# A change to a kernel

A Trainium2 kernel in raw Bass. Each change is traced through the code before it is run; then its result is given, and at the end why.

## The inputs

From the reference program:

~~~python
D_MODEL = 1024
BATCH = 1
SEQ = 256
DEPTH = 2
D_MIX = D_MODEL
MLA_HEADS = 8
NOPE_DIM = 64
ROPE_DIM = 32
V_DIM = 64
QK_DIM = NOPE_DIM + ROPE_DIM
Q_RANK = 256
KV_RANK = 128
MLA_WIDTH = MLA_HEADS * V_DIM
LRU_WIDTH = D_MIX - MLA_WIDTH
LRU_BLOCKS = 8
LRU_BLOCK = LRU_WIDTH // LRU_BLOCKS
CONV_WIDTH = 4
LRU_C = 8.0
IN_SPLITS = (Q_RANK, Q_RANK + KV_RANK, Q_RANK + KV_RANK + ROPE_DIM,
             Q_RANK + KV_RANK + ROPE_DIM + LRU_WIDTH)
IN_COLS = Q_RANK + KV_RANK + ROPE_DIM + 2 * LRU_WIDTH
D_FF = 2816
N_EXPERTS = 8
TOP_K = 2
D_FF_EXPERT = 3584
N_DENSE = (DEPTH + 1) // 2
N_MOE = DEPTH // 2
ROPE_THETA = 10000.0
Q_BLOCK = 128
EPS = 1e-6
kernel_name = "hymba_mla_rglru_moe_adaln_trunk"
~~~

The reference program's inputs, by name, type and shape:

~~~text
x: float32 [1, 256, 1024]
c: float32 [1, 1024]
positions: int32 [1, 256]
w_ada: float32 [2, 2, 1024, 3072]
b_ada: float32 [2, 2, 3072]
norm_gain: float32 [2, 2, 1024]
w_in: float32 [2, 1024, 1440]
latent_gain: float32 [2, 384]
w_q_up: float32 [2, 256, 768]
w_kv_up: float32 [2, 128, 1024]
q_gain: float32 [2, 96]
k_gain: float32 [2, 96]
conv_w: float32 [2, 4, 512]
conv_b: float32 [2, 512]
w_a: float32 [2, 8, 64, 64]
b_a: float32 [2, 512]
w_x: float32 [2, 8, 64, 64]
b_x: float32 [2, 512]
lru_lambda: float32 [2, 512]
out_gain: float32 [2, 1024]
w_out: float32 [2, 1024, 1024]
ffn_w_gate: float32 [1, 1024, 2816]
ffn_w_up: float32 [1, 1024, 2816]
ffn_w_down: float32 [1, 2816, 1024]
router_w: float32 [1, 1024, 8]
moe_w_gate: float32 [1, 8, 1024, 3584]
moe_w_up: float32 [1, 8, 1024, 3584]
moe_w_down: float32 [1, 8, 3584, 1024]
~~~

## The kernel

This version passes the check below. Parts that the changes do not touch are left out, as marked.

~~~python
from contextlib import ExitStack
import numpy as np
import concourse.bass as bass
from concourse import mybir
from concourse.alu_op_type import AluOpType as ALU
F32 = mybir.dt.float32
F32R = mybir.dt.float32r
I32 = mybir.dt.int32
U32 = mybir.dt.uint32
ACT = mybir.ActivationFunctionType
AX = mybir.AxisListType.X
P = 128
# ... lines 13 to 19 left out
SPLITS = 3
# ... lines 21 to 25 left out
def trunk(nc, x_in, c_in, pos_in, w_ada, b_ada, norm_gain, w_in, latent_gain, w_q_up, w_kv_up, q_gain, k_gain,
          conv_w, conv_b, w_a, b_a, w_x, b_x, lru_lambda, out_gain, w_out, ffn_gate, ffn_up, ffn_down,
          router_w, moe_gate, moe_up, moe_down, out):
    _, SEQ, D = x_in.shape
# ... lines 30 to 38 left out
    HALF = ROPE // 2
# ... lines 40 to 43 left out
    NE = router_w.shape[2]
    D_FFE = moe_gate.shape[3]
    LAT = Q_RANK + KV_RANK + ROPE
    NT = SEQ // P
    KD = D // P
    LT = LRU // P
# ... lines 50 to 57 left out
    with ExitStack() as ctx:
        def sb(name, cols, dt=F32):
            return ctx.enter_context(nc.sbuf_tensor(name, [P, cols], dt))
# ... lines 61 to 65 left out
        def sem(name):
            if name not in sems:
                sems[name] = ctx.enter_context(nc.semaphore(name))
            return sems[name]
        ps = ctx.enter_context(nc.psum_tensor("ps", [P, 8, 512], F32))
        PIECE = KD * EW
        HALFP = PIECE // 2
        arena = sb("arena", SLOTS * PIECE)
        CELL = 3 * D
        CELLS = SLOTS * PIECE // CELL
# ... lines 76 to 79 left out
        F, Fr = two_views("F", 3724)
        ident = sb("ident", P)
# ... lines 82 to 84 left out
        ones = sb("ones", P)
        zero = sb("zero", 2)
        iota = sb("iota", SEQ + 1)
        colA = sb("colA", 126)
        colB = sb("colB", 96)
        adav = sb("adav", 4 * 24)[:, :].rearrange("p (a n) -> p a n", a=4)
# ... lines 91 to 94 left out
        st = sb("st", 48)
        rs = sb("rs", 48)
        mx = sb("mx", 2 * H)
        den = sb("den", 2 * H)
        mark = sb("mark", 16)
# ... lines 100 to 105 stand in the diff
        tokens, tokensr = two_views("tokens", 3 * D)
        def part(buf, at, *dims):
            n = int(np.prod(dims))
            v = buf[:, at:at + n]
            if len(dims) == 1:
                return v
            names = "abcd"[:len(dims)]
            return v.rearrange(f"p ({' '.join(names)}) -> p {' '.join(names)}",
                               **{k: d for k, d in zip(names[1:], dims[1:])})
        xn = part(F, 0, NT, D)
# ... lines 116 to 128 left out
        wbd = part(work, 2560, 2, LT, P)
# ... lines 130 to 161 left out
        hnat = part(F, 0, NT, D)
        e_tg = part(F, 2048, EW)
        e_hid = part(F, 2560, EW)
        fTs_last = part(Fr, 2048, 2, EFT * P)
        sel = part(F, 3072, NT, P)
        swTr = part(Fr, 3328, NT * P)
# ... lines 168 to 175 stand in the diff
        gacc = lq.rearrange("p i n -> p (i n)")
        ynat = hT[:, 0:KD // 2, :].rearrange("p k n -> p (k n)")
        moe_gate_acc = part(tokens, 2 * D, D)
        moe_gate_bias = tokens[0:1, 0:D]
        gate_row = hT[:, KD // 2:KD, :].rearrange("p k n -> p (k n)")
# ... lines 181 to 186 left out
        SPLIT0, TOKENS = CELLS, CELLS + 2 * SPLITS * HALFP // CELL
        def place(cell, cols):
            if cell < CELLS:
                return arena[:, cell * CELL:cell * CELL + cols]
            if cell < TOKENS:
                return split[:, (cell - SPLIT0) * CELL:(cell - SPLIT0) * CELL + cols]
            return tokens[:, 0:cols]
# ... lines 194 to 198 left out
        fills = [("ada", 0, k, c, []) for k, c in enumerate(SS0)]
        fills += [("win", 0, 0, SPLIT0, [])]
        fills += [("gate", 0, i, None, []) for i in range(7)]
        fills += [("win", 0, 1, SPLIT0 + 1, [])]
        fills += [("ada", 1, 0, TOKENS, [("ada_row", 4)]), ("ada", 1, 1, 0, [])]
# ... lines 204 to 213 stand in the diff
                ((0, 3, 1, 0), (3, 3, 2, 0), (6, 2, 0, 0)))
        STEPS = [("gate", 0, k) for k in range(KD)] + [("ada", 1, k) for k in range(KD)]
        STEPS += [("gate", 1, k) for k in range(KD)] + [("ada", 2, k) for k in range(KD)]
        STEPS += [("ada", 3, k) for k in range(KD)]
        step = {name: n + 1 for n, name in enumerate(STEPS)}
# ... lines 219 to 248 left out
        pieces = [("g", 0), ("u", 0)]
# ... lines 250 to 259 left out
        for kind, a, i, cell, _ in fills:
# ... lines 261 to 263 left out
        for kind, a, i, cell, _ in late:
# ... lines 265 to 273 left out
            eng.wait_ge(late_sem(cell) if (kind, a) == ("ada", 2) else fill_sem(cell), value)
# ... lines 275 to 285 left out
        def gate_piece(a, i):
            k0, n, cell, at = GATE[a][i]
            return (part(place(cell, CELL)[:, at:at + n * D], 0, n, D),
                    w_ada[0, a, k0 * P:(k0 + n) * P, 2 * D:].rearrange("(k p) n -> p k n", p=P))
        def unit(kind, c):
            at = (WORK0 + 2 * (c % 3)) * CELL + "gud".index(kind) * HALFP
            return arena[:, at:at + HALFP]
        TABLE = 2 * NE + 1
        COUNT = 2 * TABLE
# ... lines 295 to 299 left out
        def piece_half(j):
            j = j % HP
            at = piece_slot(j // 2) * PIECE + (j % 2) * HALFP
            return arena[:, at:at + HALFP]
        def bank2(b, n=2):
            return ps[:, b:b + n, :].rearrange("p b n -> p (b n)")
# ... lines 306 to 311 stand in the diff
        rec_ms = (7, 16)
        block = ctx.enter_context(nc.Block())
        @block.sync
        def _(sp):
            sp.dma_start(x[:, :, :], x_in[0].rearrange("(t p) d -> p t d", p=P)).then_inc(sem("x_in"), 16)
            def piece(i, e):
                kind, c = pieces[i]
                at = piece_slot(i) * PIECE
# ... lines 320 to 323 left out
                else:
                    w = moe_gate if kind == "g" else moe_up
                    src = w[0, es, :, c * EW:(c + 1) * EW].rearrange("e (k p) f -> p (e k) f", p=P)
# ... lines 327 to 333 stand in the diff
                if kind == "moe":
# ... lines 335 to 344 left out
                if kind == "ada":
                    w = ada_cols(a)
                    sp.dma_start(place(cell, w), w_ada[a // 2, a % 2, i * P:(i + 1) * P, 0:w]).then_inc(s, 16)
# ... lines 348 to 377 left out
            sp.wait_ge(sem("meta"), 1)
            passes = sp.value_load(meta[0:1, COUNT:COUNT + 1], min_val=NE, max_val=2 * NE)
# ... lines 380 to 390 left out
        def _(pool):
            g = nc.gpsimd
            g.memset(ident[:, :], 0.0).then_inc(sem("g0"), 1)
            g.memset(ones[:, :], 1.0).then_inc(sem("g0"), 1)
# ... lines 395 to 402 left out
            g.affine_select(out=ident[:, :], in_=ident[:, :], compare_op=ALU.not_equal, fill=1.0, base=0,
                            pattern=[[-1, P]], channel_multiplier=1).then_inc(sem("consts"), 1)
            g.affine_select(out=tri, in_=tri, compare_op=ALU.is_gt, fill=0.0, base=0,
                            pattern=[[1, P]], channel_multiplier=-1).then_inc(sem("consts"), 1)
            g.affine_select(out=mask, in_=mask, compare_op=ALU.is_ge, fill=NEG, base=0,
                            pattern=[[-1, P]], channel_multiplier=1).then_inc(sem("consts"), 1)
            g.iota(iota[:, :], pattern=[[1, SEQ + 1]], base=0, channel_multiplier=0,
                   allow_small_or_imprecise_dtypes=True).then_inc(sem("consts"), 1)
            for l in range(DEPTH):
                if l:
                    pool.wait_ge(sem("ada_step"), step["ada", 3, 1])
                    pool.wait_ge(sem("xT_ps"), tile_count(2, 1))
                else:
# ... lines 416 to 426 stand in the diff
                        for name, value in waits:
# ... lines 428 to 432 left out
                        if kind == "bias":
                            g.dma_start(ffn_gate_bias, b_ada[0, 1, 2 * D:].unsqueeze(0))\
                                .then_inc(sem("late_bias_in"), 16)
# ... lines 436 to 438 left out
            pool.wait_ge(sem("ada_red"), 4)
            g.dma_start(moe_gate_bias, b_ada[1, 1, 2 * D:].unsqueeze(0)).then_inc(sem("late_bias_in"), 16)
# ... lines 441 to 448 stand in the diff
            tr = nc.tensor.transpose
            def ada_rows(k):
                w = place(wait_fill(pe, "ada", 0, k), 2 * D)
# ... lines 452 to 454 left out
                last.then_inc(sem("ada_row"), 1)
# ... lines 456 to 459 left out
            def ada_columns(acc, js, bank, last_step):
                pe.wait_ge(sem("ada_step"), last_step)
# ... lines 462 to 465 left out
            def ada_reduce(acc, n, bank, last_step):
                ada_columns(acc, range(n), bank, last_step).then_inc(sem("ada_red"), 1)
            def norm_transposes():
                for t in range(NT):
                    pe.wait_ge(sem("xn"), t + 1)
# ... lines 471 to 479 left out
                pe.wait_ge(sem("xn"), 2 * n + t + 1)
# ... lines 481 to 487 left out
            def mixer(l):
# ... lines 489 to 497 left out
                    row_columns(rowbuf, 6).then_inc(sem("ada_red"), 1)
# ... lines 499 to 502 left out
                    pe.wait_ge(sem("x_new"), 2 * NT)
# ... lines 504 to 534 left out
                        last.then_inc(sem("rec_ps"), 1)
# ... lines 536 to 546 left out
                        pe.wait_ge(sem("ada_step"), step["gate", 0, KD - 1])
                        gate_row_sums(gacc, 2)
                last.then_inc(sem("rec_ps"), 1)
# ... lines 550 to 586 left out
                for half in range(2):
                    mm(ps[:, 4 + half, :].rearrange("p (h n) -> p h n", h=4), identr[:, :], four, start=True, stop=False,
                       skip_group_check=True)
                    for h in range(4 * half, 4 * half + 4):
                        last = mm(ps[:, 4 + half, (h % 4) * P:(h % 4 + 1) * P], qT[0:QK, h, 0:P], kT[0:QK, h, 0:P],
# ... lines 592 to 598 stand in the diff
                for b in range(4):
                    bank = (6, 7, 0, 1)[b]
                    mm(ps[:, bank, :].rearrange("p (h n) -> p h n", h=2)[:, :, P:2 * P], identr[:, :], two,
                       start=True, stop=False, skip_group_check=True)
                    for h in (2 * b, 2 * b + 1):
                        last = mm(ps[:, bank, (h % 2) * SEQ:(h % 2 + 1) * SEQ], qT[0:QK, h, P:2 * P], kT[0:QK, h, :],
                                  start=False, stop=True, skip_group_check=True)
# ... lines 606 to 612 stand in the diff
                    last = tr(ps[:, 4 + h // 4, (h % 4) * P:(h % 4 + 1) * P], s0[:, h, :], ident[:, :])
                last.then_inc(sem("pT_ps"), 1)
# ... lines 615 to 644 left out
                parts = [part(place(wait_fill(pe, "wout", l, i), 3 * D), 0, 3, D) for i in range(3)]
# ... lines 646 to 663 left out
                for t in range(NT):
                    for half in range(2):
                        if t == 1 and half == 1:
                            pe.wait_ge(sem("ms"), rec_ms[l])
# ... lines 668 to 673 stand in the diff
                    mm(out_, h, xh, start=first, stop=False, skip_group_check=True)
                    mm(out_, h, xl, start=False, stop=False, skip_group_check=True)
                    return mm(out_, lo, xh, start=False, stop=last_, skip_group_check=True)
# ... lines 677 to 711 left out
            def experts():
                def logits(t):
# ... lines 714 to 716 left out
                    last.then_inc(sem("lg_ps"), 1)
                tile_transposes(3, 0)
                for i in range(SPLITS):
                    mm(ps[:, 0, 0:1], ident[:, :], zero[:, 0:1], start=True, stop=True).then_inc(sem("w_used"), 1)
# ... lines 721 to 733 left out
                pe.wait_ge(sem("chosen"), 1)
                both = rs[:, 0:NT * NE]
                first = rs[:, 0:NE].unsqueeze(1).broadcast_to([P, 2, NE])
                mm(ps[:, 2, 0:2 * NE], tri, both, start=True, stop=False, skip_group_check=True)
# ... lines 738 to 749 stand in the diff
                last_spread(passes)
            def gather(p):
                pe.wait_ge(sem("sel"), p + 1)
                for k in range(KD):
                    for t in range(NT):
                        last = mm(ps[:, 2 + k // 4, (k % 4) * P:(k % 4 + 1) * P], hnat[:, t, k * P:(k + 1) * P],
# ... lines 756 to 766 stand in the diff
                pe.wait_ge(sem("yl"), p + 1)
                pe.wait_ge(sem("hT_lo"), 2 * p + 2)
# ... lines 769 to 783 left out
            def one_pass(p):
# ... lines 785 to 790 left out
                for j in range(HP):
# ... lines 792 to 812 left out
                            last = triple(ps[:, 2 * (c % 2) + (kind == "u"), :], hTh[:, kk, :], hTl[:, kk, :],
                                          (j % SPLITS, k * EW), EW, kk == 0, kk == KD - 1)
# ... lines 815 to 827 stand in the diff
                    if j == SWT_AFTER:
# ... lines 829 to 833 left out
            tr(ps[:, 0, P:P + 96], rowsB[0:96, :], ident[0:96, 0:96]).then_inc(sem("cols_ps"), 1)
# ... lines 835 to 842 left out
        def _(act):
# ... lines 844 to 852 left out
            for at, v in ((CB, conv_b), (BA, b_a), (BX, b_x), (LM, lru_lambda)):
                act.dma_start(r[at:at + 8, :], v.rearrange("l (j p) -> (l j) p", p=P)).then_inc(s, 16)
# ... lines 855 to 858 left out
            for l in range(DEPTH):
                for i, v in enumerate((q_gain, k_gain)):
# ... lines 861 to 881 stand in the diff
                for j in range(KD // 2):
                    last = A(hT[:, j, t * P:(t + 1) * P], ps[:, tile_bank(n, t), j * P:(j + 1) * P], ACT.Identity,
                             bias=adav[:, n, j:j + 1], scale=adaA[:, n, j:j + 1])
# ... lines 885 to 899 stand in the diff
                act.wait_ge(sem("ada_row"), KD)
                A(rowbuf, ps[:, 7, :], ACT.Copy).then_inc(sem("row_sb"), 1)
                act.wait_ge(sem("xT_ps"), 1)
                act.wait_ge(sem("mod"), 1)
# ... lines 904 to 907 left out
            def mixer(l):
                norm(2 * l)
                for t in range(NT):
                    act.wait_ge(sem("cn"), 2 * l + t + 1)
                    for i, (a, b) in enumerate(((0, Q_RANK), (Q_RANK, RAW), (RAW, LAT))):
                        last = A(sq[:, t, a:b], cn[:, t, a:b], ACT.Square, scale=float((b - a) ** -0.5),
# ... lines 914 to 920 stand in the diff
                for i in range(LT):
# ... lines 922 to 924 left out
                act.wait_ge(sem("rec_ps"), 2 * l + 2)
                A(gr, bank2(0).rearrange("p (i n) -> p i n", i=LT), ACT.Copy).then_inc(sem("rec_sb"), 1)
                act.wait_ge(sem("rec_sb"), l + 1)
                A(lq, gr, ACT.Square).then_inc(sem("g_sq"), 1)
                def squares(t):
# ... lines 930 to 939 left out
                    A(v_sb[:, t, :].rearrange("p (h n) -> p h n", h=H), kv[:, :, NOPE:NOPE + V], ACT.Copy,
                      scale=rs[:, 33 + 3 * t:34 + 3 * t]).then_inc(sem("v"), 1)
# ... lines 942 to 960 left out
                def exps(n, buf, b0, keys, at, heads):
                    act.wait_ge(sem("nmax"), 3 * l + n + 1)
                    per = 512 // keys
                    for h in heads:
                        src = ps[:, b0 + (h - heads[0]) // per, (h % per) * keys:(h % per + 1) * keys]
                        last = A(buf[:, h, :], src, ACT.Exp, bias=mx[:, at + h:at + h + 1], scale=SCALE,
                                 accum_out=den[:, at + h:at + h + 1])
# ... lines 968 to 994 left out
                for t in range(NT):
                    A(part(work, (11776, 12288)[t], H * V), osb[:, t, :, :].rearrange("p h n -> p (h n)"), ACT.Square,
                      accum_out=st[:, t:t + 1]).then_inc(sem("ss_o"), 1)
# ... lines 998 to 1009 left out
                else:
                    act.wait_ge(sem("piece0_in"), 16)
                    act.wait_ge(sem("wout_done"), 12)
                    A(wh[:, 0, :], piece_half(0), ACT.Copy).then_inc(sem("w_hi"), 1)
            def dense():
                def high(n):
# ... lines 1016 to 1019 left out
                    A(wh[:, n % SPLITS, :], unit(kind, c), ACT.Copy).then_inc(sem("f_hi"), 1)
                sum_squares(1)
                for t in range(NT):
                    evacuate_tile(1, t)
                    for half, ready in enumerate(("hT_act", "hT_dve")):
                        act.wait_ge(sem(ready), tile_count(1, t))
                        A(hh[:, 4 * half:4 * half + 4, t * P:(t + 1) * P], hT[:, 4 * half:4 * half + 4, t * P:(t + 1) * P],
                          ACT.Copy).then_inc(sem("hh"), 1)
                high(1)
                high(2)
                for n, (kind, c) in enumerate(units):
                    if kind == "u":
                        act.wait_ge(sem("f_wused"), n + 1)
                        A(f_tg, ps[:, 2 * (c % 2), :], ACT.Tanh, scale=0.5).then_inc(sem("f_tanh"), 1)
                        act.wait_ge(sem("f_hid"), c + 1)
                        A(fh[:, c % 2, :], f_hid, ACT.Copy).then_inc(sem("fh"), 1)
# ... lines 1036 to 1042 stand in the diff
                for t in range(NT):
                    act.wait_ge(sem("hnat_ps"), t + 1)
# ... lines 1045 to 1051 stand in the diff
                act.wait_ge(sem("meta"), 1)
                passes = act.value_load(meta[0:1, COUNT:COUNT + 1], min_val=NE, max_val=2 * NE)
                with act.Fori(0, passes) as p:
                    one_pass(p)
            def high(p, j):
# ... lines 1057 to 1060 left out
                A(wh[:, j % SPLITS, :], piece_half(j), ACT.Copy).then_inc(sem("w_hi"), 1)
            def high_h(p):
                for half in range(2):
                    act.wait_ge(sem("gath_ps"), 2 * p + half + 1)
                    A(hTh[:, half * 4:half * 4 + 4, :].rearrange("p k n -> p (k n)"), ps[:, 2 + half, :], ACT.Copy)\
                        .then_inc(sem("hT_hi"), 1)
            def one_pass(p):
                for j in range(HP):
                    if j == 0:
                        act.wait_ge(sem("y_sb"), p + 1)
                        A(yh, ynat, ACT.Copy).then_inc(sem("yh"), 1)
# ... lines 1072 to 1094 left out
        def _(dve):
            v = nc.vector
            chain = [0]
            def link(ins):
                chain[0] += 1
                ins.then_inc(sem("dve"), 1)
                dve.wait_ge(sem("dve"), chain[0])
            roots = [0]
            def steps(kind, a, ks):
                for k in ks:
                    n = step[kind, a, k]
                    if kind == "ada":
                        w = place(wait_fill(dve, "ada", a, k), ada_cols(a))
                        acc = place((0, TOKENS, 0, TOKENS)[a], ada_cols(a))
                    else:
                        if a == 0:
                            dve.wait_ge(sem("gate_in"), 16 * len(GATE[0]))
                        else:
                            dve.wait_ge(sem("late_gate_in"), 16 * len(GATE[1]))
                        k0, _, cell, at = [g for g in GATE[a] if g[0] <= k][-1]
                        w = place(cell, CELL)[:, at + (k - k0) * D:at + (k - k0 + 1) * D]
                        acc = gacc
                    if k == 0:
                        ins = v.tensor_scalar(acc, w, cact[:, 0:1], None, ALU.mult)
                    else:
                        ins = v.scalar_tensor_tensor(out=acc, in0=w, scalar=cact[:, k:k + 1], in1=acc, op0=ALU.mult,
                                                     op1=ALU.add)
                    ins.then_inc(sem("ada_step"), 1)
                    dve.wait_ge(sem("ada_step"), n)
            def rstd(n, inv, at=0, src=None):
                roots[0] += 1
                v.tensor_scalar(st[:, at:at + n], st[:, at:at + n] if src is None else src, inv, EPS, ALU.mult, ALU.add)\
                    .then_inc(sem("ms"), 1)
                dve.wait_ge(sem("root"), roots[0])
                link(v.reciprocal(rs[:, at:at + n], rs[:, at:at + n]))
            def normalise(n, t):
                dve.wait_ge(sem("ss_n"), 2 * n + t + 1)
                rstd(1, 1.0 / D, t)
                if n == 0:
                    dve.wait_ge(sem("x_in"), 16)
                v.tensor_scalar(xn[:, t, :], x[:, t, :], rs[:, t:t + 1], None, ALU.mult).then_inc(sem("xn"), 1)
# ... lines 1136 to 1139 left out
            v.tensor_copy(colB[:, :], ps[:, 0, P:P + 96]).then_inc(sem("cols_in"), 1)
# ... lines 1141 to 1146 left out
            v.tensor_copy(mark[:, 4:5], cact[:, 0:1]).then_inc(sem("setup"), 1)
            dve.wait_ge(sem("g0"), 5)
            v.tensor_copy(cpad[:, :, 31], cact[:, :]).then_inc(sem("cpad"), 1)
# ... lines 1150 to 1156 stand in the diff
                    link(v.reciprocal(z, z))
                    link(v.tensor_tensor(z, z, m2ls[:, :], ALU.mult))
# ... lines 1159 to 1167 left out
                if i == 1:
# ... lines 1169 to 1186 left out
                    v.tensor_copy(mark[:, 5:6], cact[:, 0:1]).then_inc(sem("ang"), 1)
                if i == 2:
                    dve.wait_ge(sem("a_set"), 4)
                    v.tensor_copy(mark[:, 6:7], cact[:, 0:1]).then_inc(sem("setup"), 1)
# ... lines 1191 to 1193 left out
            def modulation(a):
                dve.wait_ge(sem("ada_red"), (1, 2, 3, 4)[a])
                n = 2 * KD
                if a == 0:
                    link(v.tensor_tensor(adav[:, 0, 0:16].rearrange("p (r i) -> p r i", r=4),
# ... lines 1199 to 1205 stand in the diff
            def gate_broadcast(a, bank):
                dve.wait_ge(sem("grow_ps"), a + 1)
                dve.wait_ge(sem("bias_in"), 16 * (a // 2 + 1))
                v.tensor_tensor(gate_home(a), bank2(bank), gate_home(a), ALU.add).then_inc(sem("gate_ok"), 1)
            def norm(n):
# ... lines 1211 to 1216 left out
                dve.wait_ge(sem("mod"), 1)
# ... lines 1218 to 1221 left out
            def evacuate_tile(n, t):
                dve.wait_ge(sem("xT_ps"), tile_count(n, t))
                dve.wait_ge(sem("mod"), n + 1)
                for j in range(KD // 2, KD):
                    last = v.tensor_scalar(hT[:, j, t * P:(t + 1) * P],
                                           ps[:, tile_bank(n, t) + 1, (j - 4) * P:(j - 3) * P],
                                           adaA[:, n, j:j + 1], adav[:, n, j:j + 1], ALU.mult, ALU.add)
                last.then_inc(sem("hT_dve"), 1)
# ... lines 1230 to 1238 left out
                    ins.then_inc(sem("x_new"), 1)
# ... lines 1240 to 1243 left out
            def rope_tables(l):
                for i in range(2):
                    g1, g2 = (gains[:, 2 * l + i:2 * l + i + 1, a:a + HALF].broadcast_to([P, NT, HALF])
# ... lines 1247 to 1258 left out
            def mixer(l):
# ... lines 1260 to 1262 left out
                rope_tables(l)
                if l == 0:
# ... lines 1265 to 1271 stand in the diff
                for t in range(NT):
                    dve.wait_ge(sem("lat_ps"), 2 * l + t + 1)
# ... lines 1274 to 1282 left out
                v.tensor_scalar(st[:, 40:46], lat, EPS, None, ALU.add).then_inc(sem("ms"), 1)
                dve.wait_ge(sem("root"), roots[0])
                v.reciprocal(rs[:, 32:38], rs[:, 40:46]).then_inc(sem("rl"), 1)
# ... lines 1286 to 1306 left out
                def heads(t):
# ... lines 1308 to 1325 left out
                    last.then_inc(sem("ms"), 1)
                    roots[0] += 1
                    dve.wait_ge(sem("root"), roots[0])
# ... lines 1329 to 1344 left out
                dve.wait_ge(sem("qkT_ps"), 4 * l + 4)
# ... lines 1346 to 1352 stand in the diff
                v.tensor_copy(PT[:, 0, :, :].rearrange("p h n -> p (h n)"), bank2(4)).then_inc(sem("pT_d"), 1)
# ... lines 1354 to 1393 left out
                def update(t, half, n, scale):
# ... lines 1395 to 1400 left out
                    if n and half:
                        ins.then_inc(sem("x_new"), 1)
# ... lines 1403 to 1405 left out
                rstd(NT, 1.0 / (H * V))
# ... lines 1407 to 1412 stand in the diff
                        .then_inc(sem("gate_ok"), 1)
# ... lines 1414 to 1423 left out
                update(0, 1, 1, rs[:, 4:5])
# ... lines 1425 to 1431 stand in the diff
                    dve.wait_ge(sem("f_hi"), n + 1)
                    v.tensor_tensor(wl[:, n % SPLITS, :], unit(*units[n]), wh[:, n % SPLITS, :].bitcast(F32),
                                    ALU.subtract).then_inc(sem("f_lo"), 1)
                def low_tokens(t):
                    ts = slice(t * P, (t + 1) * P)
                    for half in range(2):
                        hs = slice(4 * half, 4 * half + 4)
# ... lines 1439 to 1444 stand in the diff
                low(1)
                low(2)
                for n, (kind, c) in enumerate(units):
# ... lines 1448 to 1461 left out
                    if kind == "u" and c == 2:
                        steps("gate", 1, (6,))
                        dve.wait_ge(sem("late_bias_in"), 16)
                        v.tensor_tensor(gacc[0:1, :], gacc[0:1, :], ffn_gate_bias, ALU.add).then_inc(sem("gate_ok"), 1)
                        dve.wait_ge(sem("gate_ok"), 2)
                        steps("gate", 1, (7,))
# ... lines 1468 to 1474 stand in the diff
                normalise(2, 0)
                down_update(1, 1)
                normalise(2, 1)
            def experts():
# ... lines 1479 to 1483 left out
                for t in range(NT):
                    dve.wait_ge(sem("lg_ps"), t + 1)
# ... lines 1486 to 1490 left out
                link(v.tensor_tensor(one.rearrange("p t r e -> p (t r) e"),
                                     iota[:, 0:NE].unsqueeze(1).broadcast_to([P, 2 * NT, NE]),
                                     idf.rearrange("p t r -> p (t r)").unsqueeze(2).broadcast_to([P, 2 * NT, NE]),
                                     ALU.is_equal))
                chosen = rs[:, 0:NT * NE]
# ... lines 1496 to 1503 stand in the diff
                per = part(F, 2724, NE)
                inc = part(F, 2716, NE)
                v.tensor_scalar(per, ps[:, 2, 2 * NE:3 * NE], float(P), 1.0, ALU.is_gt, ALU.add)
                for t in range(NT):
                    last = v.tensor_scalar(sel[:, t, :], iota[:, 1:P + 1], posm[:, t, 0:1], None, ALU.is_equal)
                last.then_inc(sem("sel"), 1)
                dve.wait_ge(sem("sel"), 1)
# ... lines 1511 to 1528 left out
                link(v.tensor_scalar(st[:, 10:12], st[:, 8:10], 0.5, 0.5, ALU.mult, ALU.add))
                link(v.tensor_scalar(st[:, 8:10], st[:, 8:10], -0.5, 0.5, ALU.mult, ALU.add))
                for r, w in ((0, st[:, 8:10]), (1, st[:, 10:12])):
# ... lines 1532 to 1538 stand in the diff
                passes = dve.value_load(meta[0:1, COUNT:COUNT + 1], min_val=NE, max_val=2 * NE)
                with dve.Fori(0, passes) as p:
# ... lines 1541 to 1558 left out
            def select(p):
                e = dve.value_load(meta[0:1, bass.ds(p, 1)], min_val=0, max_val=NE - 1)
                second = dve.value_load(meta[0:1, bass.ds(p + TABLE, 1)], min_val=0, max_val=1)
# ... lines 1562 to 1568 stand in the diff
            def one_pass(p):
                for j in range(HP):
# ... lines 1571 to 1587 left out
                    if j in turn_after:
                        c = turn_after[j]
                        dve.wait_ge(sem("fT_hi"), p * ECHUNKS + c + 1)
# ... lines 1591 to 1596 stand in the diff
                        dve.wait_ge(sem("w_used"), (p + 1) * HP + SPLITS)
                        dve.wait_ge(sem("swT"), p + 1)
                        v.scalar_tensor_tensor(out=ynat, in0=bank2(4), scalar=w_slot, in1=gate_row, op0=ALU.mult,
# ... lines 1600 to 1624 left out
~~~

## The check

Each version is built for the chip and then run in the instruction-level simulator with its race detector on. The run must end, and the outputs must be finite and agree with the reference within bounds. A version can fail by a data race, a semaphore race, a deadlock, NaN or inf, wrong values, a read of memory that it has not written, or a refusal by the build. The simulator fills memory that was never written with NaN and refuses most reads of bytes that still belong to an earlier tile. The race detector takes semaphore waits and drains, with what follows from them, as order. Queue order serves between TensorE's matmuls and transposes, except in the row-tile case below; on another engine it does not order a compute instruction's write after an earlier compute instruction's read, whatever the distance. It also counts as data races, when nothing orders them, two engines on one PSUM bank and 32-partition quadrant, reads included; two matmuls from different row tiles of one tiling mode into one bank and quadrant; and two Pool instructions in which different Q7 cores both read or both write the same 16 partitions, the cores being counted from each operand's start partition. A wait on an engine's compute instruction covers its earlier compute instructions. Most reads of SBUF or PSUM bytes last written under another tensor's name are refused, padding included.

## Change 1, to the kernel above

~~~diff
--- before.py
+++ after.py
@@ -100,6 +100,8 @@
         posm = sb("posm", NT * NE)[:, :].rearrange("p (t e) -> p t e", t=NT)
         wts = sb("wts", NT * NE)[:, :].rearrange("p (t e) -> p t e", t=NT)
         meta = sb("meta", 2 * (2 * NE + 1) + 1, I32)
+        slot_row = sb("slot_row", 1, U32)
+        h_rows = nc.dram_tensor("h_rows", (SEQ, D), F32, kind="Internal").ap()
         split, splitr = two_views("split", 2 * SPLITS * HALFP)
         wh = splitr[:, 0:SPLITS * HALFP].rearrange("p (s n) -> p s n", s=SPLITS)
         wl = splitr[:, SPLITS * HALFP:].rearrange("p (s n) -> p s n", s=SPLITS)
@@ -168,8 +170,9 @@
         swT = swTr.bitcast(F32)
         yh = part(tokensr, 2 * KD * P, D)
         yl = part(Fr, 2048, D)
-        w_tok = rs[:, 32:34]
-        w_slot = rs[:, 34:35]
+        w_row = rs[:, 32:36].rearrange("p (t c) -> p t c", t=NT)
+        w_slot = rs[:, 36:37]
+        hrow = part(F, 0, D)
         rowbuf = part(work, 12800, 512)
         cpad = part(work, 17728, KD, 63)
         pick = part(work, 18232, 8)
@@ -204,10 +207,11 @@
         fills += [("win", 0, 2, SPLIT0 + 2, [])]
         fills += [("ada", 1, 2, 1, []), ("ada", 1, 3, 2, [])]
         fills += [("win", 0, 3, SPLIT0 + 3, [])]
+        fills += [("ada", 1, 4, 5, [("ada_row", 6)])]
         fills += [("bias", 0, 0, None, [])]
-        fills += [("ada", 1, 4, 5, [("ada_row", 6)]), ("ada", 1, 5, 6, []), ("ada", 1, 6, 8, [("ada_row", 8)]),
-                  ("ada", 1, 7, 7, [("ada_red", 1)])]
+        fills += [("ada", 1, 5, 6, [])]
         fills += [("small", 0, 0, None, [("wbd_zero", 1)])]
+        fills += [("ada", 1, 6, 0, [("ada_step", 8 + 2)]), ("ada", 1, 7, 1, [("ada_step", 8 + 3)])]
         fills += [("wout", 0, i, SPLIT0 + (0, 1, 3)[i], [("rec_ps", 2)] if i == 0 else []) for i in range(3)]
         GATE = (((0, 1, 1, 2 * D), (1, 1, 2, 2 * D), (2, 1, TOKENS, 2 * D), (3, 1, 5, 2 * D), (4, 1, 6, 2 * D),
                  (5, 1, 7, 2 * D), (6, 2, 4, 512)),
@@ -306,6 +310,7 @@
         up_done = {c: 2 * pieces.index(("u", c)) + 1 for c in range(ECHUNKS)}
         turn_after = {up_done[c] + (2 if c < ECHUNKS - 1 else 1): c for c in range(ECHUNKS)}
         GATHER_AFTER = up_done[ECHUNKS - 1]
+        ROWS_AFTER = 2 * pieces.index(("d", 3))
         SWT_AFTER = SPLIT_H_AFTER = GATHER_AFTER + 2
         assert (ECHUNKS - 1) % 2 == 0
         silu_after = {j: c for c, j in up_done.items()}
@@ -327,7 +332,7 @@
                     dst = part(arena, at, KD, EW)
                 sp.dma_start(dst, src).then_inc(sem(f"piece{piece_slot(i)}_in"), 16)
             for n, (kind, a, i, cell, waits) in enumerate(fills):
-                if n == 1:
+                if n == 3:
                     sp.wait_ge(sem("rowsA_in"), 16 * 12)
                 for name, value in waits:
                     sp.wait_ge(sem(name), value)
@@ -416,11 +421,10 @@
                     pool.wait_ge(sem("cols_in"), 1)
                     pool.wait_ge(sem("xT_ps"), 1)
                     pool.wait_ge(sem("setup"), 2)
-                g.memset(wbd[:, 0, :, :], 0.0).then_inc(sem("g2"), 1)
-                g.memset(wbd[:, 1, :, :], 0.0).then_inc(sem("g2"), 1)
+                g.memset(wbd[:, 0, :, :], 0.0).then_inc(sem("pad"), 1)
+                g.memset(wbd[:, 1, :, :], 0.0).then_inc(sem("pad"), 1)
                 g.memset(xp[:, :, 0:TAPS - 1], 0.0).then_inc(sem("pad"), 1)
-                pool.wait_ge(sem("g2"), 2 * (l + 1))
-                pool.wait_ge(sem("pad"), l + 1)
+                pool.wait_ge(sem("pad"), 3 * (l + 1))
                 g.memset(mark[:, 0:1], 0.0).then_inc(sem("wbd_zero"), 1)
                 if l == 0:
                     for kind, a, k, cell, waits in late:
@@ -441,8 +445,20 @@
             pool.wait_ge(sem("hnat_ps"), 2)
             g.memset(swT, 0.0).then_inc(sem("no_outputs"), 1)
             g.memset(ynat, 0.0).then_inc(sem("no_outputs"), 1)
-            pool.wait_ge(sem("no_outputs"), 2)
+            g.iota(w_row[:, :, 1:2], pattern=[[P, NT], [1, 1]], base=0, channel_multiplier=1,
+                   allow_small_or_imprecise_dtypes=True).then_inc(sem("no_outputs"), 1)
+            pool.wait_ge(sem("no_outputs"), 3)
             g.memset(mark[:, 3:4], 0.0).then_inc(sem("y_sb"), 1)
+            pool.wait_ge(sem("hnat"), 2)
+            g.dma_start(h_rows.rearrange("(t p) d -> p t d", p=P), hnat).then_inc(sem("late_bias_in"), 16)
+            pool.wait_ge(sem("meta"), 1)
+            pool.wait_ge(sem("late_bias_in"), 48)
+            passes = pool.value_load(meta[0:1, COUNT:COUNT + 1], min_val=NE, max_val=2 * NE)
+            with pool.Fori(0, passes) as p:
+                pool.wait_ge(sem("slot_row"), p + 1)
+                pool.value_load(meta[0:1, bass.ds(p, 1)], min_val=0, max_val=NE - 1)
+                g.indirect_dma_start(hrow, None, h_rows, bass.IndirectOffsetOnAxis(ap=slot_row[:, 0:1], axis=0))\
+                    .then_inc(sem("hrow"), 16)
         @block.tensor
         def _(pe):
             mm = nc.tensor.matmul
@@ -592,7 +608,8 @@
                                   start=False, stop=True, skip_group_check=True)
                 last.then_inc(sem("s_ps"), 1)
                 turn_qk(1)
-                ada_reduce(place(TOKENS, 3 * D), 2 * KD, 2, step["ada", 2 * l + 1, KD - 1])
+                if l == 1:
+                    ada_reduce(place(TOKENS, 3 * D), 2 * KD, 2, step["ada", 3, KD - 1])
                 pe.wait_ge(sem("qT"), 2 * l + 2)
                 pe.wait_ge(sem("kT"), 2 * l + 2)
                 two = maskr.unsqueeze(1).broadcast_to([P, 2, P])
@@ -606,7 +623,8 @@
                     if b % 2:
                         last.then_inc(sem("s_ps"), 1)
                 pe.wait_ge(sem("xr"), l + 1)
-                pe.wait_ge(sem("mod"), 2 * l + 2)
+                if l == 1:
+                    pe.wait_ge(sem("mod"), 4)
                 gates(0, range(LT))
                 pe.wait_ge(sem("p"), 3 * l + 1)
                 for h in range(H):
@@ -668,6 +686,8 @@
                         project(t, half, LT, 2 * t + half)
             def dense():
                 tile_transposes(1, 0)
+                pe.wait_ge(sem("x_new"), 1)
+                ada_reduce(place(TOKENS, 3 * D), 2 * KD, 0, step["ada", 1, KD - 1])
                 tile_transposes(1, 1)
                 def triple(out_, w, xh, xl, first, last_):
                     h, lo = (s[:, w[0], w[1]:w[1] + P] for s in (wh, wl))
@@ -738,12 +758,12 @@
                 mm(ps[:, 2, NE:3 * NE].rearrange("p (a e) -> p a e", a=2), ones[:, :], first, start=False, stop=False,
                    skip_group_check=True)
                 mm(ps[:, 2, 2 * NE:3 * NE], ones[:, :], rs[:, NE:2 * NE], start=False, stop=True, skip_group_check=True)\
-                    .then_inc(sem("rank_ps"), 1)
+                    .then_inc(sem("lg_ps"), 1)
                 pe.wait_ge(sem("hnat"), 2)
                 gather(0)
                 pe.wait_ge(sem("meta"), 1)
                 weights(0)
-                pe.wait_ge(sem("gate_row"), 1)
+                pe.wait_ge(sem("gate_row"), 2)
                 passes = pe.value_load(meta[0:1, COUNT:COUNT + 1], min_val=NE, max_val=2 * NE)
                 with pe.Fori(0, passes) as p:
                     one_pass(p)
@@ -756,11 +776,22 @@
                                   sel[:, t, :], start=(t == 0), stop=(t == NT - 1))
                     if k % 4 == 3:
                         last.then_inc(sem("gath_ps"), 1)
+            def slot_rows(p):
+                pe.wait_ge(sem("sel"), p + 1)
+                for t in range(NT):
+                    last = mm(ps[:, 7, 0:1], sel[:, t, :], w_row[:, t, 1:2], start=(t == 0), stop=(t == NT - 1))
+                last.then_inc(sem("row_ps"), 1)
+            def turn_rows(p):
+                pe.wait_ge(sem("hrow"), 16 * p)
+                for k in range(KD):
+                    last = tr(ps[:, 2 + k // 4, (k % 4) * P:(k % 4 + 1) * P], hrow[:, k * P:(k + 1) * P], ident[:, :])
+                    if k % 4 == 3:
+                        last.then_inc(sem("gath_ps"), 1)
             def weights(p):
                 for t in range(NT):
                     tr(ps[:, 7, t * P:(t + 1) * P], sel[:, t, :], ident[:, :])
                 for t in range(NT):
-                    last = mm(ps[:, 7, NT * P:NT * P + 1], sel[:, t, :], w_tok[:, t:t + 1], start=(t == 0),
+                    last = mm(ps[:, 7, NT * P:NT * P + 1], sel[:, t, :], w_row[:, t, 0:1], start=(t == 0),
                               stop=(t == NT - 1))
                 last.then_inc(sem("swT_ps"), 1)
             def spread(p):
@@ -815,13 +846,17 @@
                     last.then_inc(sem("w_used"), 1)
                     if j == 2:
                         spread(p)
+                    if j == ROWS_AFTER:
+                        slot_rows(p + 1)
                     if j == GATHER_AFTER:
-                        gather(p + 1)
+                        turn_rows(p + 1)
                     if j in turn_after:
                         c = turn_after[j]
                         pe.wait_ge(sem("e_hid"), p * ECHUNKS + c + 1)
                         if c == 1:
                             pe.wait_ge(sem("swT"), p + 1)
+                        if c == 5:
+                            pe.wait_ge(sem("slot_row"), p + 1)
                         for f in range(EFT):
                             last = tr(ps[:, 6 + c % 2, f * P:(f + 1) * P], e_hid[:, f * P:(f + 1) * P], ident[:, :])
                         last.then_inc(sem("fT_ps"), 1)
@@ -861,21 +896,27 @@
                     act.dma_start(gains[:, 2 * l + i, :], v[l:l + 1, NOPE:QK].broadcast_to([P, ROPE]))\
                         .then_inc(sem("gains_in"), 16)
             act.dma_start(rw, router_w[0].rearrange("(k p) e -> p k e", p=P)).then_inc(sem("rw_in"), 16)
+            act.wait_ge(sem("x_in"), 16)
+            for t in range(NT):
+                A(xn[:, t, :], x[:, t, :], ACT.Square, accum_out=st[:, t:t + 1]).then_inc(sem("ss_n"), 1)
             act.wait_ge(sem("cols_in"), 1)
             A(cact[:, :], colA[:, C0:C0 + KD], ACT.Tanh, scale=0.5).then_inc(sem("a_set"), 1)
             A(m2ls[:, :], colA[:, LM:LM + 8], ACT.Abs).then_inc(sem("a_set"), 1)
             act.wait_ge(sem("a_set"), 2)
             A(m2ls[:, :], m2ls[:, :], ACT.Exp, scale=-1.0).then_inc(sem("a_set"), 1)
+            roots = [0]
+            def root(n, at=0):
+                roots[0] += 1
+                act.wait_ge(sem("ms"), roots[0])
+                A(rs[:, at:at + n], st[:, at:at + n], ACT.Sqrt).then_inc(sem("root"), 1)
+            root(1, 0)
+            root(1, 1)
             act.wait_ge(sem("ang"), 1)
             A(cs.rearrange("p t i n -> p i t n"), ang, ACT.Sin).then_inc(sem("a_set"), 1)
             act.wait_ge(sem("consts"), 3)
             A(identr[:, :], ident[:, :], ACT.Copy).then_inc(sem("a_set"), 1)
             A(maskr, mask, ACT.Copy).then_inc(sem("a_set"), 1)
-            roots = [0]
-            def root(n, at=0):
-                roots[0] += 1
-                act.wait_ge(sem("ms"), roots[0])
-                A(rs[:, at:at + n], st[:, at:at + n], ACT.Sqrt).then_inc(sem("root"), 1)
+            A(mark[:, 8:9], ones[:, 0:1], ACT.Sqrt)
             def evacuate_tile(n, t):
                 act.wait_ge(sem("xT_ps"), tile_count(n, t))
                 act.wait_ge(sem("mod"), n + 1)
@@ -885,15 +926,12 @@
                 last.then_inc(sem("hT_act"), 1)
             def sum_squares(n):
                 for t in range(NT):
-                    if n:
-                        act.wait_ge(sem("x_new"), 2 * (n - 1) + t + 1)
+                    act.wait_ge(sem("x_new"), 2 * (n - 1) + t + 1)
                     A(xn[:, t, :], x[:, t, :], ACT.Square, accum_out=st[:, t:t + 1]).then_inc(sem("ss_n"), 1)
                     root(1, t)
             def norm(n):
-                if n == 0:
-                    act.wait_ge(sem("x_in"), 16)
-                sum_squares(n)
                 if n:
+                    sum_squares(n)
                     for t in range(NT):
                         evacuate_tile(n, t)
                     return
@@ -914,7 +952,7 @@
                                  accum_out=st[:, 32 + 3 * t + i:33 + 3 * t + i])
                 last.then_inc(sem("ss_l"), 1)
                 root(3 * NT, 40)
-                act.wait_ge(sem("pad"), l + 1)
+                act.wait_ge(sem("pad"), 3 * (l + 1))
                 act.wait_ge(sem("rec_ps"), 2 * l + 1)
                 A(xp[:, :, TAPS - 1:], bank2(6).rearrange("p (i n) -> p i n", i=LT), ACT.Copy).then_inc(sem("xp"), 1)
                 act.wait_ge(sem("xp"), l + 1)
@@ -1036,7 +1074,7 @@
                     if n + SPLITS < len(units):
                         high(n + SPLITS)
                 act.wait_ge(sem("grow_ps"), 2)
-                A(gacc, bank2(2), ACT.Copy).then_inc(sem("ffn_gate"), 1)
+                A(gacc, bank2(2), ACT.Copy).then_inc(sem("gate_row"), 1)
             def experts():
                 norm(3)
                 high(0, 1)
@@ -1045,7 +1083,7 @@
                     A(hnat[:, t, :], bank2(4 + 2 * t), ACT.Copy).then_inc(sem("hnat"), 1)
                 act.wait_ge(sem("grow_ps"), 4)
                 A(gate_row, bank2(0), ACT.Copy).then_inc(sem("gate_row"), 1)
-                act.wait_ge(sem("w_dif"), 1)
+                act.wait_ge(sem("chosen"), 2)
                 A(st[:, 8:10], st[:, 8:10], ACT.Tanh, scale=0.5).then_inc(sem("w_exp"), 1)
                 high_h(0)
                 high(0, 2)
@@ -1150,7 +1188,7 @@
             dve.wait_ge(sem("consts"), 1)
             v.tensor_reduce(pick, ident.rearrange("p (g r) -> p r g", g=4)[:, 0:8, :], AX, ALU.add)\
                 .then_inc(sem("cpad"), 1)
-            for i in range(4):
+            for i in (3, 0, 1, 2):
                 if i == 0:
                     z, z2, pz = st[:, 0:8], st[:, 8:16], st[:, 16:24]
                     link(v.tensor_scalar(z, m2ls[:, :], 2.0, None, ALU.add))
@@ -1199,7 +1237,7 @@
                                          ps[:, 6, 0:32].rearrange("p (i r) -> p r i", i=4)[:, 0:4, :],
                                          colB[:, 0:16].rearrange("p (r i) -> p r i", r=4), ALU.add))
                 else:
-                    link(v.tensor_tensor(adav[:, a, 0:n], ps[:, (0, 2, 0, 2)[a], 0:n], colB[:, 24 * a:24 * a + n], ALU.add))
+                    link(v.tensor_tensor(adav[:, a, 0:n], ps[:, (0, 0, 0, 2)[a], 0:n], colB[:, 24 * a:24 * a + n], ALU.add))
                 v.scalar_tensor_tensor(out=adaA[:, a, :], in0=adav[:, a, 8:16], scalar=1.0,
                                        in1=colA[:, NG + 8 * a:NG + 8 * a + 8], op0=ALU.add, op1=ALU.mult)\
                     .then_inc(sem("mod"), 1)
@@ -1265,7 +1303,7 @@
                     steps("gate", 0, range(KD))
                     steps("ada", 1, range(5))
                     gate_broadcast(0, 2)
-                    steps("ada", 1, (5, 6, 7))
+                    steps("ada", 1, (5,))
                 else:
                     gate_broadcast(2, 6)
                     steps("ada", 3, range(KD))
@@ -1346,7 +1384,8 @@
                 v.tensor_copy(kT[0:QK, :, P:2 * P], ps[0:QK, 0:2, :].rearrange("p b (h n) -> p (b h) n", h=4))\
                     .then_inc(sem("kT"), 1)
                 taps((TAPS - 1,))
-                modulation(2 * l + 1)
+                if l == 1:
+                    modulation(3)
                 row_max(1, 6, 2, SEQ, 0)
                 row_max(2, 0, 2, SEQ, 4)
                 dve.wait_ge(sem("pT_ps"), 3 * l + 1)
@@ -1407,6 +1446,8 @@
                 for t in range(NT):
                     for half in range(2):
                         update(t, half, 0, rs[:, t:t + 1])
+                    if l == 0:
+                        steps("ada", 1, (6 + t,))
                 if l == 1:
                     dve.wait_ge(sem("late_bias_in"), 32)
                     v.tensor_tensor(moe_gate_acc[0:1, :], moe_gate_acc[0:1, :], moe_gate_bias, ALU.add)\
@@ -1425,7 +1466,8 @@
                 update(1, 0, 1, rs[:, 5:6])
                 normalise(2 * l + 1, 0)
                 update(1, 1, 1, rs[:, 5:6])
-                evacuate_tile(2 * l + 1, 0)
+                if l == 1:
+                    evacuate_tile(3, 0)
                 normalise(2 * l + 1, 1)
             def dense():
                 def low(n):
@@ -1439,6 +1481,8 @@
                         dve.wait_ge(sem("hh"), 2 * t + half + 1)
                         v.tensor_tensor(hl[:, hs, ts], hT[:, hs, ts], hh[:, hs, ts].bitcast(F32), ALU.subtract)\
                             .then_inc(sem("hl"), 1)
+                modulation(1)
+                evacuate_tile(1, 0)
                 low_tokens(0)
                 evacuate_tile(1, 1)
                 low_tokens(1)
@@ -1468,7 +1512,7 @@
                     if kind == "d" and 1 <= c < 1 + KD:
                         steps("ada", 2, (c - 1,))
                 modulation(2)
-                dve.wait_ge(sem("ffn_gate"), 1)
+                dve.wait_ge(sem("gate_row"), 1)
                 down_update(0, 0)
                 down_update(0, 1)
                 down_update(1, 0)
@@ -1496,8 +1540,8 @@
                 v.tensor_tensor(chosen.rearrange("p (t e) -> p t e", t=NT), one[:, :, 0, :], one[:, :, 1, :],
                                 ALU.add).then_inc(sem("chosen"), 1)
                 v.tensor_tensor(st[:, 8:10].unsqueeze(2), top[:, :, 1:2], top[:, :, 0:1], ALU.subtract)\
-                    .then_inc(sem("w_dif"), 1)
-                dve.wait_ge(sem("rank_ps"), 1)
+                    .then_inc(sem("chosen"), 1)
+                dve.wait_ge(sem("lg_ps"), NT + 1)
                 dve.wait_ge(sem("chosen"), 1)
                 link(v.scalar_tensor_tensor(out=posm.rearrange("p t e -> p (t e)"), in0=ps[:, 2, 0:NT * NE], scalar=1.0,
                                             in1=chosen, op0=ALU.add, op1=ALU.mult))
@@ -1532,7 +1576,7 @@
                     last = v.tensor_tensor(one[:, :, r, :], one[:, :, r, :], bc(w, NE), ALU.mult)
                 link(last)
                 link(v.tensor_tensor(wts, one[:, :, 0, :], one[:, :, 1, :], ALU.add))
-                v.tensor_copy(w_tok.unsqueeze(2), wts[:, :, 0:1]).then_inc(sem("meta"), 1)
+                v.tensor_copy(w_row[:, :, 0:1], wts[:, :, 0:1]).then_inc(sem("meta"), 1)
                 low_h(0)
                 low(0, 1)
                 low(0, 2)
@@ -1562,7 +1606,7 @@
                 slots = iota[:, bass.ds(second * P + 1, P)]
                 for t in range(NT):
                     v.tensor_scalar(sel[:, t, :], slots, posm[:, t, bass.ds(e, 1)], None, ALU.is_equal)
-                v.tensor_copy(w_tok.unsqueeze(2), wts[:, :, bass.ds(e, 1)]).then_inc(sem("sel"), 1)
+                v.tensor_copy(w_row[:, :, 0:1], wts[:, :, bass.ds(e, 1)]).then_inc(sem("sel"), 1)
             def add(p, t):
                 dve.wait_ge(sem("spread_ps"), 2 * p + t + 1)
                 v.tensor_tensor(x[:, t, :], x[:, t, :], bank2(2 + 2 * t), ALU.add).then_inc(sem("x_add"), 1)
@@ -1591,6 +1635,9 @@
                         high, low_ = fT_parts(c)
                         v.tensor_tensor(low_, ps[:, 6 + c % 2, :], high.bitcast(F32), ALU.subtract)\
                             .then_inc(sem("fT_lo"), 1)
+                    if j == ROWS_AFTER + 2:
+                        dve.wait_ge(sem("row_ps"), p + 1)
+                        v.tensor_copy(slot_row[:, 0:1], ps[:, 7, 0:1]).then_inc(sem("slot_row"), 1)
                     if j == SPLIT_H_AFTER:
                         low_h(p + 1)
                     if j == HP - 1:
~~~

### Trace

1. Hunks in order.
 - `slot_row` (U32, 4 bytes a partition) and DRAM `h_rows` are added.
 - `w_tok`/`w_slot` become `w_row` = `rs[:, 32:36]` as (t, c), and `rs[:, 36:37]`; `hrow` is `F[0:D]`.
 - `fills`: `("ada", 1, 6)` and `("ada", 1, 7)` move from cells 8 and 7 to 0 and 1, behind `ada_step` 10 and 11; bias moves.
 - `ROWS_AFTER` is added, and SP's `rowsA_in` wait moves from n 1 to 3.
 - Pool: `g2` folds into `pad`; an iota into `w_row`, a store to `h_rows` and a loop of indirect gathers are added.
 - PE: `ada_reduce` for a = 1 moves from `mixer(0)`, bank 2, to `dense`, bank 0.
 - PE: `rank_ps` becomes `lg_ps`, `gate_row` is awaited at 2, and `slot_rows` (bank 7) and `turn_rows` (banks 2, 3) are added.
 - ACT: first squares and roots move ahead of the sine; a spare `Sqrt` writes `mark[:, 8:9]`; `ffn_gate` becomes `gate_row`; `w_dif` becomes `chosen`.
 - DVE: setup order is (3, 0, 1, 2); ada steps 6 and 7 go into the update loop; `modulation(1)` and `evacuate_tile(1, 0)` move into `dense`; `slot_row` is copied.

2. Merged semaphores. `pad` receives three Pool increments a layer. Pool and ACT both wait `3 * (l + 1)`, so 3 and then 6, and each value needs all three. `lg_ps` gets NT = 2 from `logits` and a third from the rank matmul, all on PE; DVE waits `NT + 1` = 3. `chosen` gets two DVE increments: PE and DVE need the first, and ACT waits 2 before `A(st[:, 8:10], ...Tanh`, so the subtraction is covered. `gate_row` reaches 1 in ACT's `dense` and 2 in `experts`; DVE waits 1 and PE 2. All match.

3. `late_bias_in`. Three Pool DMAs share it, giving 16, 32 and 48. Could the `h_rows` store help meet DVE's `wait_ge(sem("late_bias_in"), 32)`? The Trainium skill's DMA page warns that increments of two DMAs in flight on one semaphore can mix. The store waits `hnat` 2, which ACT gives after `norm(3)`. That needs the layer-1 updates, which follow DVE's wait in its queue. The store is therefore not issued before the wait passes. Pool's own 48 needs all three DMAs.

4. New operands. `indirect_dma_start(hrow, None, h_rows, ...)` runs on the Pool queue, the engine for indirect DMAs. Its index is [128, 1] U32. The iota gives `t * 128 + p`, and `h_rows` is stored as `(t p) d`, so the numbers agree. `slot_rows` sums `sel` times the row number: a slot has at most one token, so its value is 0..255. An empty slot gives row 0, a finite row whose `w_slot` is 0. Every row of `h_rows` is written (t 0 and 1, p 0..127) before Pool's wait for 48 ends.

5. First read of `w_row[:, t, 1:2]`. PE reads it in pass 0 at `ROWS_AFTER`. Pool waits `no_outputs` 3, which includes the iota, before incrementing `y_sb`. ACT waits `y_sb` for `yh`, and PE's `spread` at j = 2 waits `yl` 1. The `yl` instruction is left out, but PE must use `yh` there too. DVE writes only column 0 and `rs[:, 36:37]` is disjoint. The iota is behind `hnat_ps` 2, after the layer-1 readers of `rs[:, 32:38]`.

6. `hrow` against `hnat`. They share F columns 0..1023. Pass 0: `gather(0)` reads `hnat` on PE, then `slot_rows(1)` increments `row_ps` to 1, DVE copies `slot_row`, Pool waits `slot_row` 1 and gathers. The store's read of `hnat` ended at 48. Middle pass p = 5: Pool waits 6, which follows PE's `row_ps` 6, itself behind `turn_rows(5)` of pass 4. PE waits `hrow` 16 * 6 = 96, and Pool's sixth gather brings it to 96. Last pass: one gather and one wait, so neither is left over. The next write of `slot_row` is behind `low_h(p + 1)`, hence behind `gath_ps` and the finished gather.

7. Bank 7. Chunk c uses bank `6 + c % 2`, so c = 3 and c = 5 use bank 7. The middle of the `pieces` list is left out. `ROWS_AFTER` is the first half of `("d", 3)`, whose matmuls must have waited for the split of chunk 3, so both engines' reads of bank 7 are over. DVE copies the row at `ROWS_AFTER + 2`; PE's turn of c = 5 has `wait_ge(sem("slot_row"), p + 1)`. The `weights(p + 1)` transposes come still later. Does `slot_rows(p + 1)` wait `sel` p + 2 too early for DVE? The place of `select(p + 1)` in DVE's loop is left out, so the printed lines show no cycle but do not close it.

8. `turn_rows` writes banks 2 and 3 at `GATHER_AFTER`, exactly where `gather` wrote, with two `gath_ps` increments. Reads of those banks by c = 5 precede `e_hid` 6, awaited by PE at that chunk's turn. Transposing [128, 128] blocks of `hrow` gives feature by slot, the old layout.

9. Cells. Cell 0 held ada (1, 1), whose step is 8 + 2 = 10; cell 1 held (1, 2), step 11. Both waits equal the last reader. Gate piece 0 in cell 1 starts at 2 * D, beyond the ada columns as `GATE` is laid out. SP now blocks there ahead of `wout`, but steps 10 and 11 need only gates and earlier ada fills. `GATE[1]` reuses cells 1, 2 and 0 through `late`, whose waits are left out. Whether they cover the later steps 15 and 16 is the open point of this hunk.

10. Reordered ada steps. DVE issues 5, then 6 and 7 in the update loop for t = 0 and 1, then gate 1 in `dense`, which agrees with `STEPS`. PE's `ada_reduce` waits step 16, and `ada_red` becomes 2, the value `modulation(1)` awaits. `x_new` 1 frees the bank-0 projection of tile 0. `mod` becomes 2 before `evacuate_tile(1, *)`; ACT waits the same value. Unit matmuls into bank 0 need `hl`, after `modulation(1)`. `tile_bank` is left out, so bank 0 against `tile_transposes(1, *)` cannot be closed by number. Dropping PE's `mod` wait for l = 0 removes only the guard of the bank-2 read that moved.

11. Setup. ACT's two roots now stand before `ang`, while DVE's i == 2 waits `a_set` 4, the sine. If `normalise(0, t)` came after the loop, ACT and DVE would block each other. The loop's tail is left out, yet moving i = 3 to the front is what the new ACT order needs if that branch normalises. Then `ms` 1 and 2 come first, and `z = st[:, 0:8]` overwrites `st` only after DVE waited `root` 2. The spare `Sqrt` reads `ones` behind `consts` 3, which covers Pool's earlier memset.

12. Weighing. No printed line yields a failure. The riskiest new access is the gather into `hrow` over `hnat`, closed by `pool.wait_ge(sem("slot_row"), p + 1)` and by the wait for 48. What remains are unseen late waits for cells 0 and 1 (a data race if too low), `tile_bank`, and the place of `select`. The forecast is a pass, with a data race as the main alternative.

Verdict before the run: it passes the check (chance of passing: 66 in 100).

### Result

The version passed the check. It also gave the right result on a Trainium2 chip.

## Why change 1 passed

A near version deadlocked:

~~~text
DeadlockException: Deadlock detected!
simulate(): machine quiescent with 8 timeline(s) still parked — deadlock:
  Core 0: DVE waits for PE, PE waits for SP, SP waits for DVE.
  The program has branches, so an instruction said to be still to come may never run.
  Core 0: DVE is stuck at I-4646 (TensorScalarPtr, kernel.py:1438): wout_done (Sem130) is 0 and must be >= 1. PE I-865 (Matmult, kernel.py:667) would add 1, but comes 4 instructions after I-861, where PE is stuck; 15 more instructions would add to it.
[cut]
~~~

From that version to this one:

~~~diff
--- before.py
+++ after.py
@@ -212,7 +212,6 @@
         fills += [("ada", 1, 5, 6, [])]
         fills += [("small", 0, 0, None, [("wbd_zero", 1)])]
-        fills += [("ada", 1, 6, TOKENS - 1, [("rec_ps", 2)])]
-        fills += [("ada", 1, 7, 0, [("ada_step", 8 + 2)])]
-        fills += [("wout", 0, i, SPLIT0 + (0, 1, 3)[i], [("ada_step", 8 + 7)] if i == 2 else []) for i in range(3)]
+        fills += [("ada", 1, 6, 0, [("ada_step", 8 + 2)]), ("ada", 1, 7, 1, [("ada_step", 8 + 3)])]
+        fills += [("wout", 0, i, SPLIT0 + (0, 1, 3)[i], [("rec_ps", 2)] if i == 0 else []) for i in range(3)]
         GATE = (((0, 1, 1, 2 * D), (1, 1, 2, 2 * D), (2, 1, TOKENS, 2 * D), (3, 1, 5, 2 * D), (4, 1, 6, 2 * D),
                  (5, 1, 7, 2 * D), (6, 2, 4, 512)),
~~~

The riskiest place is the order of SP's fills around the ada steps that now run in the loop over `update`. Gate steps take 1 to 8 and `("ada", 1, k)` takes 9 + k, so k = 6 and 7 are steps 15 and 16. DVE now runs them by `steps("ada", 1, (6 + t,))`, after updates that wait for `wout_done`.

The near version put `("ada", 1, 6)` in cell `TOKENS - 1`, which is `SPLIT0 + 3`, the cell of `wout` 2. That fill therefore had to wait for `("ada_step", 8 + 7)`, step 15. Before projecting, PE takes all three fills through `wait_fill(pe, "wout", l, i)`. Hence the cycle in the message: DVE waits for PE's `wout_done`, PE for SP's fill (likely `wout` 2), SP for DVE's `ada_step`.

Here pieces 6 and 7 go to cells 0 and 1, freed by `("ada_step", 8 + 2)` and `("ada_step", 8 + 3)`. Those are steps 10 and 11, inside `steps("ada", 1, range(5))`, earlier in DVE's stream than any `wout_done` wait. Of the layer-0 `wout` entries themselves only piece 0 still has a wait, `rec_ps` 2, and the two ada entries ahead of them in SP's queue wait only for steps 10 and 11, so no layer-0 `wout` fill waits for a step behind the updates. The rule, from code and message: a fill must not wait for a step queued behind a consumer of that fill.

The trace in hindsight. Step 9 decided it: "steps 10 and 11 need only gates and earlier ada fills". It did not set those waits against `wout_done`, and step 12 ranked another access as riskiest.

Step 3 is false in "the layer-1 updates, which follow DVE's wait": the four `update(t, half, 0, ...)` calls precede `wait_ge(sem("late_bias_in"), 32)`. Only those with n = 1 follow; of the `update` calls only they, at `half` 1, increment `x_new`, so the conclusion stands.

Steps 5, 7, 8, 9, 10 and 11 rested partly on left-out lines. The pass settles, for this version, the doubts over the late waits for cells 0 and 1, `tile_bank` and the place of `select`: none raised a race or a deadlock in the simulator. The chip's right result is separate evidence.

To carry over. When compute steps move behind a consumer of later fills, check each fill's reuse wait in the in-order fill queue. No fill that consumer needs may wait, itself or through an earlier entry, for one of the moved steps.
